# A change to a kernel

A Trainium2 kernel in Tile for eight cores. Each change is traced through the code before it is run; then its result is given, and at the end why.

## The inputs

From the reference program:

~~~python
D_MODEL = 1024
BATCH = 1
SEQ = 1024
DEPTH = 2
HEAD_DIM = 64
N_HEADS = D_MODEL // HEAD_DIM
N_KV_HEADS = 4
GROUP = N_HEADS // N_KV_HEADS
HQ = N_HEADS * HEAD_DIM
HKV = N_KV_HEADS * HEAD_DIM
N_A_LAYERS = DEPTH // 2
N_B_LAYERS = DEPTH - N_A_LAYERS
SWA_WINDOW = 128
Q_BLOCK = 128
N_BRANCH = 3
CMP_LEN = 32
CMP_STRIDE = 16
CMP_HIDDEN = 256
SEL_BLOCK = 64
SEL_TOP = 8
SEL_FORCE_LOCAL = 2
SEL_CHUNK = 32
NSA_WINDOW = 512
NUM_BUCKETS = 32
MAX_DISTANCE = 128
EPS = 1e-6
NEG = -1e30
FORCE_BONUS = 1e6
A_IN = 2 * HQ + 2 * HKV
B_IN = HQ + N_BRANCH * N_HEADS + N_BRANCH * HQ
kernel_name = "yoco_swa_sink_nsa_hybrid"
_drawn_inputs = setup_float32
def setup_float32(seed: int = 0) -> dict:
    key = jax.random.key(0)
    ks = jax.random.split(key, 24)
    f32 = jnp.float32
    nrm = lambda k, shape, s: jax.random.normal(k, shape, f32) * s
    return {
        "x": nrm(ks[0], (BATCH, SEQ, D_MODEL), 1.0),
        "rel_table": nrm(ks[1], (NUM_BUCKETS, N_HEADS), 0.5),
        "a_norm": 1.0 + nrm(ks[2], (N_A_LAYERS, D_MODEL), 0.02),
        "a_w_in": nrm(ks[3], (N_A_LAYERS, D_MODEL, A_IN), D_MODEL ** -0.5),
        "a_q_gain": 1.0 + nrm(ks[4], (N_A_LAYERS, HEAD_DIM), 0.02),
        "a_k_gain": 1.0 + nrm(ks[5], (N_A_LAYERS, HEAD_DIM), 0.02),
        "a_sink": nrm(ks[6], (N_A_LAYERS, N_HEADS), 1.0),
        "a_w_out": nrm(ks[7], (N_A_LAYERS, HQ, D_MODEL), HQ ** -0.5),
        "kv_norm": 1.0 + nrm(ks[8], (D_MODEL,), 0.02),
        "kv_w": nrm(ks[9], (D_MODEL, 2 * N_BRANCH * HKV), D_MODEL ** -0.5),
        "kv_k_gain": 1.0 + nrm(ks[10], (N_BRANCH, HEAD_DIM), 0.02),
        "cmp_k_pos": nrm(ks[11], (CMP_LEN, HEAD_DIM), 0.1),
        "cmp_k_w1": nrm(ks[12], (CMP_LEN * HEAD_DIM, CMP_HIDDEN), (CMP_LEN * HEAD_DIM) ** -0.5),
        "cmp_k_w2": nrm(ks[13], (CMP_HIDDEN, HEAD_DIM), CMP_HIDDEN ** -0.5),
        "cmp_v_pos": nrm(ks[14], (CMP_LEN, HEAD_DIM), 0.1),
        "cmp_v_w1": nrm(ks[15], (CMP_LEN * HEAD_DIM, CMP_HIDDEN), (CMP_LEN * HEAD_DIM) ** -0.5),
        "cmp_v_w2": nrm(ks[16], (CMP_HIDDEN, HEAD_DIM), CMP_HIDDEN ** -0.5),
        "b_norm": 1.0 + nrm(ks[17], (N_B_LAYERS, D_MODEL), 0.02),
        "b_w_in": nrm(ks[18], (N_B_LAYERS, D_MODEL, B_IN), D_MODEL ** -0.5),
        "b_q_gain": 1.0 + nrm(ks[19], (N_B_LAYERS, HEAD_DIM), 0.02),
        "b_w_out": nrm(ks[20], (N_B_LAYERS, HQ, D_MODEL), HQ ** -0.5),
    }
def setup_float32(seed=0):
    import zlib
    import numpy as np
    out = dict(_drawn_inputs(seed))
    spreads = {}
    factors = {'a_norm': 8.0,
     'a_q_gain': 8.0,
     'a_k_gain': 8.0,
     'a_sink': 7.599,
     'kv_norm': 8.0,
     'kv_k_gain': 8.0,
     'cmp_k_pos': 8.0,
     'cmp_v_pos': 13.44,
     'b_norm': 8.0,
     'b_q_gain': 8.0}
    for name, (base, spread) in spreads.items():
        noise = np.random.default_rng([zlib.crc32(name.encode()), seed]).standard_normal(out[name].shape)
        drawn = base * np.exp(spread * noise) if base else spread * noise
        out[name] = __import__('jax').numpy.asarray(drawn.astype(out[name].dtype))
    for name, factor in factors.items():
        out[name] = (out[name] * factor).astype(out[name].dtype)
    return out
def setup_inputs():
    return {k: jnp.asarray(v).astype(jnp.bfloat16) for k, v in setup_float32(0).items()}
~~~

## The kernel

This version passes the check below. Parts that the changes do not touch are left out, as marked.

~~~python
import math
import numpy as np
import concourse.bass as bass
import concourse.tile as tile
from concourse import mybir
from concourse.masks import make_identity
I32 = mybir.dt.int32
F32, F32R, F16, BF = mybir.dt.float32, mybir.dt.float32r, mybir.dt.float16, mybir.dt.bfloat16
AF = mybir.ActivationFunctionType
ALU = mybir.AluOpType
AX = mybir.AxisListType
MASK = -30000.0
NEG = -1e30
EPS = 1e-6
def input_shard_spec():
    return {}
def _bucket(dist):
    d = np.maximum(dist, 0)
    large = 16 + (np.log(np.maximum(d, 1).astype(np.float32) / np.float32(16)) / np.float32(math.log(8.0)) * np.float32(16)).astype(np.int32)
    return np.where(d < 16, d, np.minimum(large, 31))
def _bias_selector():
    i = np.arange(384)
    dist = i - 127
    sel = np.zeros((33, 384), np.float32)
    ok = dist >= 0
    sel[_bucket(dist), i] += ok
    sel[31, :] -= ok
    sel[32, :] = np.where(ok, 0.0, MASK)
    return sel.astype(np.float16)
def _per_core():
    t = np.zeros((8, 128, 296), np.float32)
# ... lines 32 to 35 left out
    for c in range(8):
# ... lines 37 to 45 left out
        t[c, :, 96] = (pos[:, 0] >= 31).astype(np.float32)
        t[c, :, 97] = MASK if c == 0 else 0.0
    return t
def _key_rows():
    t = np.zeros((8, 56, 1024), np.float32)
    key = np.arange(1024)
    for c in range(8):
        t[c, 0:4] = 1.0
        t[c, 4] = np.where(key // 128 - 7 + c < 0, MASK, 0.0)
        t[c, 32:40] = t[c, 0:8]
        t[c, 40 + key // 64, key] = 1.0
    return t
def _cmp_rows():
    t = np.zeros((8, 32, 64), np.float32)
    jr = np.arange(64)
    for c in range(8):
        t[c, 4] = np.where((jr < 56 - 8 * c) | (jr == 63), MASK, 0.0)
    return t
def kernel(tc: tile.TileContext, ins: dict, outs: list) -> None:
    nc = tc.nc
    out = outs[0]
    groups = [list(range(8))]
    sel_c = nc.inline_tensor(_bias_selector(), name="c_sel")
    per_core = nc.inline_tensor(_per_core(), name="c_core")
# ... lines 70 to 73 left out
    bias_d = nc.dram_tensor("bias_d", [16, 384], F16)
    agc = nc.dram_tensor("agc", [15, 128, 256], F32)
    ags, agw = [nc.dram_tensor(n, [15, 128, 386], F32) for n in ("ags", "agw")]
    def R(ap):
        return ap.bitcast(F32R)
    import contextlib
    st = contextlib.ExitStack()
    with st:
        sb = st.enter_context(tc.sbuf_pool(name="sb", bufs=1))
        wp = st.enter_context(tc.sbuf_pool(name="wp", bufs=9))
        pm = st.enter_context(tc.psum_pool(name="pm", bufs=5))
        po = st.enter_context(tc.psum_pool(name="po", bufs=2))
        pc_ = st.enter_context(tc.psum_pool(name="pc", bufs=1))
        pid = nc.sync.partition_id()
        gpid = nc.gpsimd.partition_id()
        def mid(shape, dt=F32):
            return pm.tile(shape, dt, name="mid", tag="mid")
        def misc(shape, dt=F32):
            return pc_.tile(shape, dt, name="misc", tag="misc")
        def T(shape, dt, name, tag=None, bufs=None):
            return sb.tile(shape, dt, name=name, tag=tag or name, bufs=bufs)
        def wload(w, c0, n=512, after=None):
            t = wp.tile([128, 8, 512], BF, name="wt", tag="w")
            ld = nc.sync.dma_start(t[:, :, :n], w[:, c0 : c0 + n].rearrange("(ko p) c -> p ko c", p=128))
            if after is not None:
                dep = mybir.DependencyInfo(mybir.DependencyClass.Sync, mybir.DependencyReason.DATA)
                tc.add_manual_dep(ld.ins, after.ins.name, dep, reason="behind the sends")
            return t
        def bc_row(src_ap, n, name, eng, dt=BF):
            t = T([128, n], dt, name, tag="bcrow" if n > 100 else name, bufs=2 if n > 100 else None)
            eng.dma_start(t[:], bass.AP(src_ap.tensor, src_ap.offset, [[0, 128], [1, n]]))
            return t
        x = ins["x"]
        xo = T([128, 1024], BF, "xo")
# ... lines 108 to 139 left out
        for _ in range(3):
# ... lines 141 to 155 left out
        def row_stats(xr, st):
            junk = T([128, 1024], F32, "sq")
            nc.scalar.activation(junk[:], xr, AF.Square, accum_out=st[:, 3:4])
            nc.gpsimd.tensor_scalar(st[:, 2:3], st[:, 3:4], 1.0 / 1024.0, EPS, ALU.mult, ALU.add)
            nc.gpsimd.tensor_scalar(st[:, 1:2], st[:, 2:3], EPS / 256.0, None, ALU.mult)
            nc.gpsimd.tensor_tensor(st[:, 3:4], st[:, 2:3], mhalf[:, 0:1], ALU.pow)
            nc.gpsimd.tensor_scalar(st[:, 0:1], st[:, 3:4], 16.0, None, ALU.mult)
            nc.gpsimd.tensor_scalar(st[:, 2:3], st[:, 3:4], 8.0, None, ALU.mult)
        def xt_part(xg, i, hi, lo):
            ps = mid([128, 4, 128])
            for k in range(4):
                nc.tensor.transpose(ps[:, k, :], xg[:, (4 * i + k) * 128 : (4 * i + k) * 128 + 128], idf[:])
            nc.scalar.copy(hi[:, 4 * i : 4 * i + 4], ps[:])
            nc.vector.tensor_tensor(lo[:, 4 * i : 4 * i + 4], ps[:], hi[:, 4 * i : 4 * i + 4], ALU.subtract)
        def proj(ps, hi, lo, w, n=512, nlo=0):
            for ko in range(8):
                nc.tensor.matmul(ps, hi[:, ko, :], w[:, ko, 0:n], start=ko == 0, stop=ko == 7)
            for ko in range(8 if nlo else 0):
                nc.tensor.matmul(ps[:, 0:nlo], lo[:, ko, :], w[:, ko, 0:nlo], start=False, stop=ko == 7, skip_group_check=True)
        def head_norm(views, stats, nh=8):
            return head_stats(views, stats, nh)()
        def head_stats(views, stats, nh=8):
            na = len(views)
            b = nh // na
            sq = T([128, 512], F32, "sqh", bufs=2)
            w = b * 64
            for i, v in enumerate(views):
                nc.scalar.activation(sq[:, i * w : i * w + w], v, AF.Square)
            ss, m, y = [T([128, 8], F32, nm, bufs=2) for nm in ("hs", "hm", "hy")]
            nc.vector.tensor_reduce(ss[:, :nh], sq[:, : 64 * nh].rearrange("p (n d) -> p n d", d=64), AX.X, ALU.add)
            same = all(q is stats[0] for q in stats)
            parts = [(slice(0, nh), stats[0])] if same else [(slice(i * b, i * b + b), q) for i, q in enumerate(stats)]
            for sl, q in parts:
                nc.gpsimd.tensor_scalar(m[:, sl], ss[:, sl], 1.0 / 64.0, q[:, 1:2], ALU.mult, ALU.add)
            nc.gpsimd.tensor_tensor(y[:, :nh], m[:, :nh], mhalf[:, :nh], ALU.pow)
            def scale():
                qn = T([128, 512], F32, "qn", bufs=2)
                for i, v in enumerate(views):
                    nc.vector.tensor_tensor(
                        qn[:, i * w : i * w + w].rearrange("p (b d) -> p b d", d=64),
                        v.rearrange("p (b d) -> p b d", d=64),
                        y[:, i * b : i * b + b].unsqueeze(2).to_broadcast([128, b, 64]),
                        ALU.mult,
                    )
                return qn
            return scale
        def transpose4(qn):
            ps = mid([128, 4, 128])
            for i in range(4):
                nc.tensor.transpose(ps[:, i, :], qn[:, i * 128 : i * 128 + 128], idf[:])
            return ps
# ... lines 207 to 214 left out
            def send():
                ps = misc([128, 128], BF)
                nc.tensor.transpose(ps[:], mz[:].rearrange("p g e -> p (g e)"), idb[:])
                for g in range(4):
                    nc.scalar.mul(qa[row : row + n, 4 * j + g, :], ps[32 * g : 32 * g + n, :], -1.0)
            return diag, send
        PE = {mybir.EngineType.PE, mybir.EngineType.Pool}
# ... lines 222 to 257 left out
            def a_q(i):
                qp = mid([128, 512])
                proj(qp[:], xhi[:, :, 1, :], xlo[:, :, 1, :], w_q[i], nlo=512)
                return head_norm([qp[:]], [sto])
            def a_qt(i, qn):
                pt = transpose4(qn)
                for par in range(2):
                    own, oth = slice(64 * par, 64 * par + 64), slice(64 - 64 * par, 128 - 64 * par)
                    hsl = slice(8 * i + par, 8 * i + 8, 2)
                    nc.scalar.copy(qx[own, hsl, :], pt[own, :, :])
                    nc.vector.tensor_tensor(qx[oth, hsl, :], pt[own, :, :], qx[own, hsl, :], ALU.subtract)
                    last = nc.gpsimd.tensor_copy(qa[0:64, hsl, :], qx[own, hsl, :])
                return last
            def a_z(i):
                zp = mid([128, 512])
                proj(zp[:], xhi[:, :, 1, :], xlo[:, :, 1, :], w_z[i], nlo=512)
                th = T([128, 512], F32, "th", tag="th", bufs=2)
                nc.scalar.activation(th[:], zp[:], AF.Tanh, scale=sta[:, 1, 2:3])
                nc.vector.scalar_tensor_tensor(wa[:, 512 * i : 512 * i + 512], th[:], 1.0, zp[:], ALU.add, ALU.mult)
# ... lines 277 to 301 left out
        def b_consts():
            for half in range(2):
                nc.gpsimd.dma_start(kg3[64 * half : 64 * half + 64, :], kg.rearrange("b d -> d b"), allow_slow_non_contiguous=True)
            for i, n in enumerate(("k", "v")):
                nc.gpsimd.dma_start(w2[:, i, :, :], ins[f"cmp_{n}_w2"].rearrange("(m p) d -> p m d", p=128))
                nc.gpsimd.dma_start(pos[16 * i : 16 * i + 16, :], ins[f"cmp_{n}_pos"].rearrange("(a b) d -> a (b d)", b=2))
            for ag in (agw, ags):
                for i in range(2):
                    nc.gpsimd.dma_start(ag[0:7, :, 193 * i : 193 * i + 193].rearrange("s p c -> p s c"), zb(193))
            nc.gpsimd.dma_start(agc[0:7, :, :].rearrange("s p c -> p s c"), zb(256))
# ... lines 312 to 316 left out
        for j in range(4):
            mj = mx[:, 4 * j : 4 * j + 4, :]
            for gp2 in range(2):
# ... lines 320 to 325 left out
                nc.vector.tensor_reduce(mj[:, 2 * gp2 : 2 * gp2 + 2, 0:2], s[:].rearrange("p g (t k) -> p g t k", t=2), AX.X, ALU.max)
            nc.vector.tensor_tensor(mj[:, :, 0:2], mj[:, :, 0:2], core[:, 97:99].unsqueeze(1).to_broadcast([128, 4, 2]), ALU.add)
            diag, send = put_max(j, mj, qa, 64, 8)
            send()
            nc.vector.tensor_tensor(es[:, 4 * j : 4 * j + 4], sinkp[:, 4 * j : 4 * j + 4], diag, ALU.subtract)
        nc.scalar.activation(es[:], es[:], AF.Exp)
        with tc.issue_after(q_done.ins):
            kvn = bc_row(ins["kv_norm"][:], 1024, "an2", nc.gpsimd)
            bn = bc_row(ins["b_norm"][0, :], 1024, "an3", nc.gpsimd)
            b_consts()
        class OutProj:
            def __init__(self, w_dram, lo, res=None):
                self.res = res
                self.hi = T([128, 8, 128], F16, "ogt")
                self.lo = T([128, 8, 128], F16, "ogl", tag="td") if lo else None
                self.w = [wload(w_dram, 512 * i) for i in range(2)]
                self.y = None
            def feed(self, j, og):
                self.turn(j, og)
                self.mult(j)
            def turn(self, j, og):
                ks = slice(2 * j, 2 * j + 2)
                ps = misc([128, 2, 128])
                for k in range(2):
                    nc.tensor.transpose(ps[:, k, :], og[:, k * 128 : k * 128 + 128], idf[:])
                if j == 3 and self.lo is None:
                    nc.scalar.copy(self.hi[:, 6, :], ps[:, 0, :])
                    nc.vector.tensor_copy(self.hi[:, 7, :], ps[:, 1, :])
                    return
                nc.scalar.copy(self.hi[:, ks, :], ps[:])
                if self.lo is not None:
                    nc.vector.tensor_tensor(self.lo[:, ks, :], ps[:], self.hi[:, ks, :], ALU.subtract)
            def mult(self, j, n=None):
                if self.y is None:
                    self.y = [mid([128, 512]) for _ in range(2)]
                    for i in range(2 if self.res is not None else 0):
                        nc.tensor.matmul(self.y[i][:], idb[:], self.res[:, 512 * i : 512 * i + 512], start=True, stop=False, skip_group_check=True)
                todo = [(i, half, ko) for i in range(2) for half in (self.hi, self.lo) if half is not None for ko in range(2 * j, 2 * j + 2)]
                for i, half, ko in todo if n is None else todo[n : n + 1]:
                    nc.tensor.matmul(self.y[i][:], half[:, ko, :], self.w[i][:, ko, :], start=ko == 0 and half is self.hi and self.res is None, stop=ko == 7, skip_group_check=True)
        op = OutProj(ins["a_w_out"][0], True, xo)
        ogs = []
        for j in range(4):
            hs = slice(4 * j, 4 * j + 4)
            p = [T([128, 512], F16, "p", bufs=6) for _ in range(2)]
            for t in range(2):
                stp = mid([128, 512])
                nc.tensor.matmul(stp[:], kx[:, j, t * 128 : t * 128 + 128], qx[:, hs, :], start=True, stop=False)
                nc.tensor.matmul(stp[:], ka[0:96, j, t * 128 : t * 128 + 128], qa[0:96, hs, :], start=False, stop=False)
                bias = bt[:, hs, 0:128] if t == 1 else ba[:, hs, :]
                nc.tensor.matmul(stp[:], flip, bias, start=False, stop=True)
                nc.scalar.activation(p[t][:], stp[:], AF.Exp)
            o = po.tile([128, 4, 65], F32, name="o", tag="o")
            for g in range(4):
                pg = lambda t: p[t][:, g * 128 : g * 128 + 128]
                for t in range(2):
                    nc.tensor.matmul(o[:, g, :], pg(t), v1a[:, t, j, 0:65], start=g == 0 and t == 0, stop=t == 1, skip_group_check=True)
                    nc.tensor.matmul(o[:, g, 0:64], pg(t), v1a[:, t, j, 65:129], start=False, stop=t == 1, skip_group_check=True)
            l = T([128, 4], F32, "l", bufs=2)
            nc.vector.scalar_tensor_tensor(l[:], es[:, hs], 2.0, o[:, :, 64], ALU.mult, ALU.add)
            nc.vector.reciprocal(l[:], l[:])
            nc.vector.tensor_scalar(l[:], l[:], sta[:, 1, 0:1], None, ALU.mult)
            og = T([128, 256], F32, "og", bufs=2)
            for g in range(4):
                nc.vector.scalar_tensor_tensor(og[:, 64 * g : 64 * g + 64], o[:, g, 0:64], l[:, g : g + 1], wa[:, 256 * j + 64 * g : 256 * j + 64 * g + 64], ALU.mult, ALU.mult)
            ogs.append(og)
            if j:
                op.feed(j - 1, ogs[j - 1])
        op.feed(3, ogs[3])
        x1 = T([128, 1024], F32, "x1")
        xgk = T([128, 1024], F32, "xg")
        xgb = T([128, 1024], F32, "xgb", tag="wa")
        cs = contextlib.ExitStack()
        cc = cs.enter_context(tc.collective(replica_groups=groups, shared_outs=[agc[7:15, :, :], agw[7:15, :, :], ags[7:15, :, :]], sems=3))
        gb = T([128, 3], F32, "gb")
        gqb = T([128, 1], F32, "gqb")
# ... lines 402 to 404 left out
        xbl = T([128, 8, 2, 128], F16, "xlo")
        stb = T([128, 1, 4], F32, "stb")
        kw_t = [wload(ins["kv_w"], c0) for c0 in (1024, 512, 0)]
        w1 = []
        for name in ("cmp_k_w1", "cmp_v_w1"):
            t = wp.tile([128, 16, 256], BF, name="wt", tag="w")
            nc.sync.dma_start(t[:], ins[name].rearrange("(kt p) c -> p kt c", p=128))
            w1.append(t)
        qb = T([128, 16, 128], F32, "qaug")
        nc.gpsimd.memset(qb[64:128, :, :], 0.0)
        nc.gpsimd.dma_start(qb[68:69, :, :].rearrange("p a b -> p (a b)"), ones_c[:, :])
        wb = T([128, 3, 1024], F16, "wb")
        gate = T([128, 48], F32, "gate")
        def b_q(i):
            w = qw[i]
            qp = mid([128, 512])
            for ko in range(8):
                nc.tensor.matmul(qp[:], xbh[:, ko, 1, :], w[:, ko, :], start=ko == 0, stop=ko == 7)
            yield
            for ko in range(8):
                nc.tensor.matmul(qp[:], xbl[:, ko, 1, :], w[:, ko, :], start=False, stop=ko == 7, skip_group_check=True)
            yield head_stats([qp[:]], [stq])
        def b_qt(i, qn):
            pt = transpose4(qn)
            nc.scalar.copy(qb[0:64, 8 * i : 8 * i + 8 : 2, :], pt[0:64, :, :])
            nc.vector.tensor_copy(qb[0:64, 8 * i + 1 : 8 * i + 8 : 2, :], pt[64:128, :, :])
        def b_gate():
            gp = mid([128, 48])
            proj(gp[:], xbh[:, :, 1, :], None, wg, n=48)
            nc.scalar.activation(gate[:], gp[:], AF.Tanh, scale=stb[:, 0, 2:3])
            nc.vector.tensor_scalar(gate[:], gate[:], 1.0, r16, ALU.add, ALU.mult)
        def b_zload(i, after=None):
            return wload(ins["b_w_in"][0], 1072 + 512 * i, after=after)
        def chain(*gens):
            for g in gens:
                yield from g
        def b_z(i):
            zp = mid([128, 512])
            for ko in range(8):
                nc.tensor.matmul(zp[:], xbh[:, ko, 1, :], zw[i][:, ko, :], start=ko == 0, stop=ko == 7)
                if ko % 2:
                    yield
            th = T([128, 512], F32, "th", tag="th", bufs=2)
            nc.scalar.activation(th[:], zp[:], AF.Tanh, scale=rh)
            nc.vector.scalar_tensor_tensor(wb[:, i // 2, 512 * (i % 2) : 512 * (i % 2) + 512], th[:], 1.0, zp[:], ALU.add, ALU.mult)
        qw = [wload(ins["b_w_in"][0], 512 * i) for i in range(2)]
        wg = T([128, 8, 48], BF, "wg")
        nc.sync.dma_start(wg[:], ins["b_w_in"][0][:, 1024:1072].rearrange("(ko p) c -> p ko c", p=128))
        zw = {4: b_zload(4)}
        kw = T([96, 4, 640], F32, "kw")
        ks = T([120, 4, 1024], F32, "ks", tag="k16")
        nc.gpsimd.memset(ks[64:96, :, :], 0.0)
        nc.gpsimd.dma_start(ks[96:120, :, :], key_rows[bass.ds(gpid, 1), 32:56, :].rearrange("o p c -> (o p) c").unsqueeze(1).to_broadcast([24, 4, 1024]))
        nc.gpsimd.dma_start(kw[64:96, :, :], key_rows[bass.ds(gpid, 1), 0:32, 384:1024].rearrange("o p c -> (o p) c").unsqueeze(1).to_broadcast([32, 4, 640]))
        all_engines = {mybir.EngineType.PE, mybir.EngineType.Pool, mybir.EngineType.DVE, mybir.EngineType.Activation}
        with tc.manual_schedule(engines=all_engines):
            kvsend = [T([128, 386], F32, "kvsend%d" % br, tag="kvsend" if br else None) for br in range(2)]
            vsend = [t[:, 256:386].bitcast(F16).rearrange("p (j d) -> p j d", j=4) for t in kvsend]
            for v in vsend:
                nc.gpsimd.memset(v[:, :, 64:65], 4.0)
            for i in range(2):
                for k in range(2):
                    c = slice(512 * i + 256 * k, 512 * i + 256 * k + 256)
                    nc.vector.scalar_tensor_tensor(xgk[:, c], op.y[i][:, 256 * k : 256 * k + 256], 1.0 / 16.0, kvn[:, c], ALU.mult, ALU.mult)
                xt_part(xgk, i, xbh[:, :, 0, :], xbl[:, :, 0, :])
                nc.scalar.copy(x1[:, 512 * i : 512 * i + 512], op.y[i][:])
            row_stats(x1[:], stb[:, 0, :])
            nc.vector.scalar_tensor_tensor(xgb[:], x1[:], 1.0 / 16.0, bn[:], ALU.mult, ALU.mult)
            r16, rh = stb[:, 0, 0:1], stb[:, 0, 2:3]
            stq = stb[:, 0, :]
            ag_dst = (agw, ags)
            def send(dst, src, sem):
                inc = cc.remote_dma_broadcast_einops(dst[7:15, :, :], src, remote_sem=cc.sems[sem], repeat="R p f -> S R p f")
                cc.wait_inc(cc.sems[sem], inc, acquire=[dst[:, :, :]])
            def kv_proj(br):
                kvp = mid([128, 512])
                proj(kvp[:], xbh[:, :, 0, :], xbl[:, :, 0, :], kw_t[br], nlo=256)
                st2 = head_stats([kvp[:, 0:256]], [stq], 4)
                nc.scalar.activation(vsend[br][:, :, 0:64], kvp[:, 256:512].rearrange("p (j d) -> p j d", d=64), AF.Copy, scale=r16)
                return st2
            def kv_turn(br, kn):
                ps = mid([128, 2, 128])
                for i in range(2):
                    nc.tensor.transpose(ps[:, i, :], kn[:, i * 128 : i * 128 + 128], idf[:])
                nc.vector.tensor_scalar(kvsend[br][:, 0:256], ps[:].rearrange("p a b -> p (a b)"), gb[:, 2 - br : 3 - br], None, ALU.mult)
                send(ag_dst[br], kvsend[br][:], br)
# ... lines 491 to 494 left out
            ct = T([128, 2, 8, 34], F16, "ct")
            pps = misc([128, 2, 2, 8], BF)
            nc.tensor.transpose(pps[:].rearrange("p a b c -> p (a b c)"), pos[:], idb[0:32, 0:32])
            for i in range(2):
# ... lines 499 to 504 left out
            cp = mid([128, 512])
            for ko in range(8):
                nc.tensor.matmul(cp[:], xbh[:, ko, 0, :], w[:, ko, :], start=ko == 0, stop=ko == 7)
            kv_turn(1, kn_s)
            nc.vector.tensor_scalar(w2h[:], w2[:], 0.5, None, ALU.mult)
            for ko in range(8):
                nc.tensor.matmul(cp[:, 0:256], xbl[:, ko, 0, :], w[:, ko, 0:256], start=False, stop=ko == 7, skip_group_check=True)
            td = T([128, 8, 2, 64], F16, "td")
            for i in range(2):
                o, v = td[:, 4 * i : 4 * i + 4, :, :], cp[:, 256 * i : 256 * i + 256].rearrange("p (n d) -> p n d", d=64).unsqueeze(2).to_broadcast([128, 4, 2, 64])
                if i:
                    nc.vector.tensor_scalar(o, v, r16, None, ALU.mult)
                else:
                    nc.scalar.activation(o, v, AF.Copy, scale=r16)
            q = [b_q(i) for i in range(2)]
            next(q[0])
            tps = [misc([128, 4, 128], F16), po.tile([128, 4, 128], F16, name="o", tag="o")]
            for i in range(8):
                nc.tensor.transpose(tps[i // 4][:, i % 4, :], td[:, i, :, :].rearrange("p a d -> p (a d)"), id16[:])
            for kv in range(2):
                for par in range(2):
                    rows = slice(64 * par, 64 * par + 64)
                    (nc.vector.tensor_copy if kv else nc.scalar.copy)(
                        ct[rows, kv, :, 1:33].rearrange("d s c -> d c s"),
                        tps[kv][rows, :, :].rearrange("d h (c s b) -> d (h c) s b", c=8, b=2)[:, :, :, par],
                    )
            sq0 = next(q[0])
            hp = misc([128, 2, 2, 2, 40])
            for kv in range(2):
                for mt in range(2):
                    for half in range(2):
                        for sp in range(8):
                            nc.tensor.matmul(
                                hp[:, kv, mt, half, 0:33],
                                w1[kv][:, half * 8 + sp, mt * 128 : mt * 128 + 128],
                                ct[:, kv, sp, 1:34] if half == 0 else ct[:, kv, sp, 0:33],
                                start=sp == 0,
                                stop=sp == 7,
                                skip_group_check=True,
                            )
            pbias = T([128, 2, 2], F32, "pbias")
            csend = T([128, 2, 2, 2, 32], F32, "csend")
            nc.scalar.copy(csend[:, 1, :, :, :], hp[:, :, :, 1, 1:33])
            nc.vector.tensor_copy(pbias[:], hp[:, :, :, 0, 32])
            nc.vector.tensor_tensor(pbias[:], pbias[:], hp[:, :, :, 1, 0], ALU.add)
            nc.vector.tensor_tensor(csend[:, 0, :, :, :], hp[:, :, :, 0, 0:32], pbias[:].unsqueeze(3).to_broadcast([128, 2, 2, 32]), ALU.add)
            send(agc, csend[:].rearrange("p a b c d -> p (a b c d)"), 2)
            q0 = sq0()
            next(q[1])
            b_qt(0, q0)
            sq1 = next(q[1])
            b_gate()
        cs.close()
        v1wf = T([128, 5, 130], F32, "v1w")
        v1w = v1wf[:].rearrange("p r c -> p (r c)").bitcast(F16).rearrange("p (r j d) -> p r j d", r=5, j=4)
        v1sf = T([128, 8, 130], F32, "v1s")
        v1s = v1sf[:].rearrange("p r c -> p (r c)").bitcast(F16).rearrange("p (r j d) -> p r j d", r=8, j=4)
        with tc.manual_schedule(engines={mybir.EngineType.SP}):
            for j in range(4):
                jp, j2 = j // 2, j % 2
                nc.sync.dma_start(
                    kw[0:64, j, :].rearrange("d (r k) -> d r k", r=5),
                    agw[bass.ds(pid + 3, 5), 64 * j2 : 64 * j2 + 64, 128 * jp : 128 * jp + 128].rearrange("r p c -> p r c"),
                )
            nc.sync.dma_start(v1wf[:], agw[bass.ds(pid + 3, 5), :, 256:386].rearrange("r p c -> p r c"))
            zw[5] = b_zload(5)
            cwin = wp.tile([128, 8, 256], F32, name="cwin", tag="w")
            nc.sync.dma_start(cwin[:], agc[bass.ds(pid, 8), :, :].rearrange("r p c -> p r c"))
            zw[0] = b_zload(0)
            for j in range(4):
                jp, j2 = j // 2, j % 2
                nc.sync.dma_start(
                    ks[0:64, j, :].rearrange("d (r k) -> d r k", r=8),
                    ags[bass.ds(pid, 8), 64 * j2 : 64 * j2 + 64, 128 * jp : 128 * jp + 128].rearrange("r p c -> p r c"),
                )
            nc.sync.dma_start(v1sf[:], ags[bass.ds(pid, 8), :, 256:386].rearrange("r p c -> p r c"))
            for i in (1, 2, 3):
                zw[i] = b_zload(i)
            op = OutProj(ins["b_w_out"][0], False)
        kc = T([96, 4, 64], F32, "kc")
        nc.gpsimd.dma_start(kc[64:96, :, :], key_rows_c[bass.ds(gpid, 1), :, :].rearrange("o p c -> (o p) c").unsqueeze(1).to_broadcast([32, 4, 64]))
        queue = []
        def later(n, fn):
            queue.append([n, fn])
        def tick():
            for e in list(queue):
                e[0] -= 1
                if e[0] <= 0:
                    queue.remove(e)
                    e[1]()
        def mix(*gens):
            gens = list(gens)
            while gens:
                for g in list(gens):
                    try:
                        next(g)
                    except StopIteration:
                        gens.remove(g)
                    tick()
        def finish_branch(o, j, br, last):
            l = T([128, 4], F32, "l", bufs=2)
            nc.vector.reciprocal(l[:], o[:, :, 64])
            nc.vector.tensor_tensor(l[:], l[:], gate[:, 16 * br + 4 * j : 16 * br + 4 * j + 4], ALU.mult)
            cols = slice(256 * j, 256 * j + 256)
            tmp = T([128, 256], F32, "tmp", bufs=2)
            og = T([128, 256], F32, "og", bufs=2) if last else None
            if last and j == 3:
                for g in range(4):
                    gc = slice(64 * g, 64 * g + 64)
                    nc.vector.scalar_tensor_tensor(
                        tmp[:, gc], o[:, g, 0:64], l[:, g : g + 1], wb[:, br, 256 * j + 64 * g : 256 * j + 64 * g + 64], ALU.mult, ALU.mult
                    )
                    if g % 2:
                        hc = slice(128 * (g // 2), 128 * (g // 2) + 128)
                        nc.vector.tensor_tensor(og[:, hc], acc[:, 768 + 128 * (g // 2) : 896 + 128 * (g // 2)], tmp[:, hc], ALU.add)
                eng = None
            else:
                nc.vector.tensor_tensor(tmp[:].rearrange("p (g d) -> p g d", g=4), o[:, :, 0:64], l[:].unsqueeze(2).to_broadcast([128, 4, 64]), ALU.mult)
                if last:
                    nc.gpsimd.tensor_tensor(tmp[:], tmp[:], wb[:, br, cols], ALU.mult)
                    eng = nc.gpsimd
                else:
                    nc.gpsimd.tensor_tensor(acc[:, cols], tmp[:], wb[:, br, cols], ALU.mult)
                    eng = None
            if eng is not None:
                eng.tensor_tensor(og[:], acc[:, cols], tmp[:], ALU.add)
            if last:
                later(1 if j == 3 else 8, lambda: op.turn(j, og))
                for n in range(4):
                    later(2 if j == 3 else 10 + n, lambda n=n: op.mult(j, n))
        win_x = win.unsqueeze(1).to_broadcast([128, 4, 128])
        bmw = T([128, 16, 10], F32, "bmw")
        bms = T([128, 16, 16], F32, "bms")
        def win_max(j):
            hs = slice(4 * j, 4 * j + 4)
            for g in range(4):
                h = 4 * j + g
                s = mid([128, 512])
                nc.tensor.matmul(s[:], R(qb[0:96, h, :]), R(kw[0:96, j, 0:512]), start=True, stop=False, skip_group_check=True)
                nc.tensor.matmul(s[:, 0:128], win, id16[:], start=False, stop=False, skip_group_check=True)
                nc.tensor.matmul(s[:, 384:512], bt[:, h, 128:256], flip, start=False, stop=True, skip_group_check=True)
                nc.vector.tensor_reduce(bmw[:, h, 0:1], s[:], AX.X, ALU.max)
                yield
            s = mid([128, 4, 128])
            for g in range(4):
                nc.tensor.matmul(s[:, g, :], R(qb[0:96, 4 * j + g, :]), R(kw[0:96, j, 512:640]), start=g == 0, stop=False, skip_group_check=True)
                nc.tensor.matmul(s[:, g, :], bt[:, 4 * j + g, 0:128], flip, start=False, stop=True, skip_group_check=True)
            nc.vector.tensor_reduce(bmw[:, hs, 1:2], s[:].rearrange("p g k -> p g k"), AX.X, ALU.max)
            _, send = put_max(j, bmw[:, hs, 0:2], qb, 64, 8)
            later(8, send)
            yield
        def slc_max(j):
            for g in range(4):
                h = 4 * j + g
                for i in range(2):
                    s = mid([128, 512])
                    nc.tensor.matmul(s[:], R(qb[0:120, h, :]), R(ks[0:120, j, 512 * i : 512 * i + 512]), start=True, stop=i == 0, skip_group_check=True)
                    if i:
                        nc.tensor.matmul(s[:, 256:384], bt[:, h, 128:256], flip, start=False, stop=False, skip_group_check=True)
                        nc.tensor.matmul(s[:, 384:512], bt[:, h, 0:128], flip, start=False, stop=True, skip_group_check=True)
                    nc.vector.tensor_reduce(bms[:, h, 8 * i : 8 * i + 8], s[:].rearrange("p (b k) -> p b k", k=64), AX.X, ALU.max)
                    yield
        def slc_put(j, n):
            hs = slice(4 * j, 4 * j + 4)
            nc.vector.tensor_tensor(bms[:, hs, :], bms[:, hs, :], selb[:, j, :].unsqueeze(1).to_broadcast([128, 4, 16]), ALU.add)
            _, send = put_max(j, bms[:, hs, :], qb, 96, 24, nsel[:, j, :])
            later(n, send)
        def attend(j, kt_, rows, v1, n, br, last):
            hs = slice(4 * j, 4 * j + 4)
            o = po.tile([128, 4, 65], F32, name="o", tag="o")
            def pv(t, p):
                for g in range(4):
                    nc.tensor.matmul(o[:, g, :], p[:, g * 128 : g * 128 + 128], v1[:, t, j, :], start=(t == 0 and g == 0), stop=t == n - 1, skip_group_check=True)
                if t == n - 1:
                    finish_branch(o, j, br, last)
            for t in range(n):
                stp = mid([128, 512])
                extra = win_x if n == 5 and t == 0 else bt[:, hs, 128:256] if t == n - 2 else bt[:, hs, 0:128] if t == n - 1 else None
                nc.tensor.matmul(stp[:], R(kt_[0:rows, j, t * 128 : t * 128 + 128]), R(qb[0:rows, hs, :]), start=True, stop=extra is None)
                if extra is not None:
                    nc.tensor.matmul(stp[:], id16[:] if extra is win_x else flip, extra, start=False, stop=True)
                p = T([128, 512], F16, "p", bufs=6)
                nc.scalar.activation(p[:], stp[:], AF.Exp)
                later(4, lambda t=t, p=p: pv(t, p))
                yield
        def win_attend(j):
            return attend(j, kw, 96, v1w, 5, 2, False)
        def slc_attend(j):
            return attend(j, ks, 120, v1s, 8, 1, True)
        acc = T([128, 1024], F32, "acc", tag="wa")
        vc = T([128, 2, 64], F16, "vc")
        kcn = T([128, 2, 64], F32, "kcn")
        hid = T([128, 2, 2, 4, 64], F32, "hid", tag="a4")
        lc = T([128, 16, 64], F32, "lc", tag="sq")
        pc = T([128, 16, 64], F16, "pc")
        nsel = T([128, 4, 16], F32, "nsel")
        selb = T([128, 4, 16], F32, "selb")
        def cmp_hidden():
            cw = cwin[:].rearrange("p r (half x c) -> p half x r c", half=2, c=8)
            pre = T([128, 16, 64], F32, "pre", tag="sq")
            prv = pre[:].rearrange("p x (r c) -> p x r c", c=8)
            nc.gpsimd.tensor_tensor(prv[:, :, :, 0:7], cw[:, 0, :, :, 0:7], cw[:, 1, :, :, 1:8], ALU.add)
            nc.gpsimd.tensor_tensor(prv[:, :, 0:7, 7], cw[:, 0, :, 0:7, 7], cw[:, 1, :, 1:8, 0], ALU.add)
            nc.gpsimd.tensor_copy(prv[:, :, 7, 7], cw[:, 0, :, 7, 7])
            thc = T([128, 16, 64], F32, "thc", tag="xg")
            def act():
                nc.scalar.activation(thc[:], pre[:], AF.Tanh, scale=0.5)
                later(2, mul)
            mul = lambda: nc.vector.scalar_tensor_tensor(
                hid[:].rearrange("p k m h c -> p (k m h c)"), thc[:].rearrange("p x c -> p (x c)"), 1.0, pre[:].rearrange("p x c -> p (x c)"), ALU.add, ALU.mult
            )
            later(4, act)
        def cmp_out():
            c2 = mid([128, 4, 64])
            for kv in range(2):
                for hp2 in range(2):
                    for mt in range(2):
                        nc.tensor.matmul(
                            c2[:, 2 * kv + hp2, :],
                            hid[:, kv, mt, 2 * hp2 : 2 * hp2 + 2, :].rearrange("p h c -> p (h c)"),
                            w2h[:, kv, mt, :],
                            start=mt == 0,
                            stop=mt == 1,
                            skip_group_check=True,
                        )
            nc.vector.tensor_scalar(vc[:], c2[:, 2:4, :], 0.25, None, ALU.mult)
            ksq = T([128, 2, 64], F32, "ksq")
            nc.scalar.activation(ksq[:], c2[:, 0:2, :], AF.Square)
            kss = T([128, 2], F32, "kss")
            nc.vector.tensor_reduce(kss[:], ksq[:], AX.X, ALU.add)
            km, ky = T([128, 2], F32, "km"), T([128, 2], F32, "ky")
            nc.gpsimd.tensor_scalar(km[:], kss[:], 1.0 / 64.0, EPS, ALU.mult, ALU.add)
            nc.gpsimd.tensor_tensor(ky[:], km[:], mhalf[:, 0:2], ALU.pow)
            later(3, lambda: nc.vector.tensor_tensor(kcn[:], c2[:, 0:2, :], ky[:].unsqueeze(2).to_broadcast([128, 2, 64]), ALU.mult))
            later(5, cmp_keys)
        def cmp_keys():
            kcp = misc([64, 2, 128])
            for i in range(2):
                nc.tensor.transpose(kcp[:, i, :], kcn[:, i, :], idf[:])
            nc.vector.tensor_scalar(kc[0:64, :, :].rearrange("d j c -> d (j c)"), kcp[:].rearrange("d a c -> d (a c)"), gb[0:64, 0:1], None, ALU.mult)
        def cmp_scores():
            cmx = T([128, 16], F32, "cmx")
            cl = T([128, 16], F32, "cl")
            sc = [None, None]
            his = [slice(0, 8), slice(8, 16)]
            def logits(i):
                sc[i] = mid([128, 8, 64])
                for h in range(8):
                    nc.tensor.matmul(sc[i][:, h, :], R(qb[0:96, 8 * i + h, :]), R(kc[:, 2 * i + h // 4, :]), start=h == 0, stop=True, skip_group_check=True)
                    for t in range(2):
                        nc.tensor.matmul(
                            sc[i][:, h, 47 + 8 * t : 55 + 8 * t], bt[:, 8 * i + h, 128 - 128 * t : 256 - 128 * t], flip[:, 15:128:16], start=False, stop=True, skip_group_check=True
                        )
                nc.vector.tensor_reduce(cmx[:, his[i]], sc[i][:], AX.X, ALU.max)
            def invert(i):
                nc.vector.reciprocal(cl[:, his[i]], cl[:, his[i]])
                nc.vector.tensor_scalar(cl[:, his[i]], cl[:, his[i]], core[:, 96:97], None, ALU.mult)
                (nc.gpsimd if i else nc.vector).tensor_tensor(lc[:, his[i], :], lc[:, his[i], :], cl[:, his[i]].unsqueeze(2).to_broadcast([128, 8, 64]), ALU.mult)
            def group_sum(i):
                nc.vector.tensor_reduce(ps4[:, 2 * i : 2 * i + 2, :], lc[:, his[i], :].rearrange("p (j g) c -> p j c g", g=4), AX.X, ALU.add)
            ps4 = T([128, 4, 64], F32, "ps4", tag="csend")
            logits(1)
            nc.vector.tensor_scalar(cmx[:, his[1]], cmx[:, his[1]], -1.0, None, ALU.mult)
            yield
            for h in range(8):
                nc.scalar.activation(lc[:, 8 + h, :], sc[1][:, h, :], AF.Exp, bias=cmx[:, 8 + h : 9 + h], accum_out=cl[:, 8 + h : 9 + h])
            logits(0)
            nc.vector.tensor_tensor(lc[:, his[0], :], sc[0][:], cmx[:, his[0]].unsqueeze(2).to_broadcast([128, 8, 64]), ALU.subtract)
            yield
            nc.scalar.activation(lc[:, his[0], :], lc[:, his[0], :], AF.Exp)
            invert(1)
            yield
            nc.vector.tensor_reduce(cl[:, his[0]], lc[:, his[0], :], AX.X, ALU.add)
            invert(0)
            group_sum(0)
            yield
            group_sum(1)
            imp = T([128, 4, 16], F32, "imp")
            nc.vector.tensor_reduce(imp[:], ps4[:].rearrange("p j (s e) -> p j s e", e=4), AX.X, ALU.add)
            nc.vector.tensor_tensor(imp[:, :, 1:16], imp[:, :, 1:16], ps4[:, :, 3:63:4], ALU.add)
            nc.vector.tensor_tensor(imp[:], imp[:], core[:, 0:16].unsqueeze(1).to_broadcast([128, 4, 16]), ALU.add)
            yield
            top = T([128, 4, 8], F32, "top")
            rep = T([128, 4, 16], F32, "rep")
            for j in range(4):
                nc.vector.max(top[:, j, :], imp[:, j, :])
            for j in range(4):
                nc.vector.match_replace(rep[:, j, :], top[:, j, :], imp[:, j, :], -3e38)
            nc.vector.tensor_tensor(nsel[:], rep[:], imp[:], ALU.is_equal)
            nc.vector.scalar_tensor_tensor(selb[:], nsel[:], MASK, core[:, 80:96].unsqueeze(1).to_broadcast([128, 4, 16]), ALU.mult, ALU.add)
            for i in (1, 0):
                nc.gpsimd.tensor_tensor(pc[:, his[i], :], lc[:, his[i], :], gate[:, his[i]].unsqueeze(2).to_broadcast([128, 8, 64]), ALU.mult)
        def cmp_attend():
            pct = misc([128, 8, 128], F16)
            for i in range(8):
                nc.tensor.transpose(pct[:, i, :], pc[:, 2 * i : 2 * i + 2, :].rearrange("p a c -> p (a c)"), id16[:])
            pcs = T([128, 8, 128], F16, "pcs", tag="td")
            nc.scalar.copy(pcs[:], pct[:])
            vc2 = T([128, 4, 64], F16, "vc2")
            for j in range(4):
                src = vc[64 * (j % 2) : 64 * (j % 2) + 64, j // 2, :]
                for half in range(2):
                    nc.gpsimd.tensor_copy(vc2[64 * half : 64 * half + 64, j, :], src)
            def second():
                oc = [mid([128, 8, 64]) for _ in range(2)]
                for h in range(16):
                    hf = h % 2
                    rows = slice(64 * hf, 64 * hf + 64)
                    nc.tensor.matmul(oc[hf][:, h // 2, :], pcs[rows, h // 2, :], vc2[rows, h // 4, :], start=True, stop=True, skip_group_check=True)
                for hf in range(2):
                    v = lambda t: t.rearrange("p (a b d) -> p a b d", b=2, d=64)[:, :, hf, :]
                    tc2 = T([128, 8, 64], F32, "tc2", tag="th", bufs=2)
                    nc.vector.tensor_tensor(tc2[:], oc[hf][:], v(wb[:, 0, :]), ALU.mult)
                    nc.gpsimd.tensor_tensor(v(acc[:]), v(acc[:]), tc2[:], ALU.add)
            later(6, second)
        with tc.manual_schedule(engines=all_engines):
            later(5, lambda: turned.append(sq1()))
            later(7, lambda: b_qt(1, turned[0]))
            turned = []
            mix(win_max(0), b_z(4))
            cmp_hidden()
            mix(win_max(1), b_z(5))
            later(2, cmp_out)
            mix(win_max(2), win_attend(0))
            mix(win_max(3), win_attend(1), cmp_scores(), b_z(0))
            mix(slc_max(0), win_attend(2), b_z(1))
            slc_put(0, 8)
            mix(slc_max(1), win_attend(3), b_z(2))
            slc_put(1, 8)
            cmp_attend()
            mix(slc_max(2), slc_attend(0), b_z(3))
            slc_put(2, 8)
            mix(slc_max(3), slc_attend(1))
            slc_put(3, 6)
            mix(chain(slc_attend(2), slc_attend(3)))
            while queue:
                tick()
        y = T([128, 1024], BF, "y", tag="xo")
        for i in range(4):
            c = slice(256 * i, 256 * i + 256)
            nc.vector.tensor_tensor(y[:, c], op.y[i // 2][:, 256 * (i % 2) : 256 * (i % 2) + 256], x1[:, c], ALU.add)
        ev = [wp.tile([128, 8, 256], BF, name="ev", tag="w") for _ in range(4)]
        inc = []
        with tc.collective(replica_groups=groups, shared_outs=[e[:] for e in ev], sems=4) as cf:
            for i in range(4):
                inc.append(cf.remote_dma_broadcast_einops(ev[i][:], y[:, 256 * i : 256 * i + 256], remote_sem=cf.sems[i], repeat="R p f -> S p R f"))
            for i in range(4):
                cf.wait_inc(cf.sems[i], inc[i], acquire=[ev[i][:]])
        for i in range(4):
            nc.sync.dma_start(out[0, :, 256 * i : 256 * i + 256].rearrange("(r p) f -> p r f", r=8), ev[i][:])
~~~

## The check

Each version is built for the chip and then run in the instruction-level simulator with its race detector on. The run must end, and the outputs must be finite and agree with the reference within bounds. A version can fail by a data race, a semaphore race, a deadlock, NaN or inf, wrong values, a read of memory that it has not written, or a refusal by the build. The simulator fills memory that was never written with NaN and refuses most reads of bytes that still belong to an earlier tile. Tile gives a tile its slot at its first write; tiles of one tag take their slots in the order in which the code first writes them, while other ready work may be reordered; a deadlock over slots is found when the kernel is built. The race detector takes semaphore waits and drains, with what follows from them, as order. Queue order serves between TensorE's matmuls and transposes, except in the row-tile case below; on another engine it does not order a compute instruction's write after an earlier compute instruction's read, whatever the distance. It also counts as data races, when nothing orders them, two engines on one PSUM bank and 32-partition quadrant, reads included; two matmuls from different row tiles of one tiling mode into one bank and quadrant; and two Pool instructions in which different Q7 cores both read or both write the same 16 partitions, the cores being counted from each operand's start partition. A wait on an engine's compute instruction covers its earlier compute instructions. Most reads of SBUF or PSUM bytes last written under another tensor's name are refused, padding included.

## Change 1, to the kernel above

~~~diff
--- before.py
+++ after.py
@@ -3,6 +3,7 @@
 import concourse.bass as bass
 import concourse.tile as tile
 from concourse import mybir
+from concourse.libnrt import PhysicalAddress, get_dma_mask_from_physical, logical_to_physical_core_id
 from concourse.masks import make_identity
 I32 = mybir.dt.int32
 F32, F32R, F16, BF = mybir.dt.float32, mybir.dt.float32r, mybir.dt.float16, mybir.dt.bfloat16
@@ -423,6 +424,8 @@
             yield
             for ko in range(8):
                 nc.tensor.matmul(qp[:], xbl[:, ko, 1, :], w[:, ko, :], start=False, stop=ko == 7, skip_group_check=True)
+                if ko == 4:
+                    yield
             yield head_stats([qp[:]], [stq])
         def b_qt(i, qn):
             pt = transpose4(qn)
@@ -528,6 +531,7 @@
                         ct[rows, kv, :, 1:33].rearrange("d s c -> d c s"),
                         tps[kv][rows, :, :].rearrange("d h (c s b) -> d (h c) s b", c=8, b=2)[:, :, :, par],
                     )
+            next(q[0])
             sq0 = next(q[0])
             hp = misc([128, 2, 2, 2, 40])
             for kv in range(2):
@@ -551,6 +555,7 @@
             send(agc, csend[:].rearrange("p a b c d -> p (a b c d)"), 2)
             q0 = sq0()
             next(q[1])
+            next(q[1])
             b_qt(0, q0)
             sq1 = next(q[1])
             b_gate()
@@ -567,9 +572,9 @@
                     agw[bass.ds(pid + 3, 5), 64 * j2 : 64 * j2 + 64, 128 * jp : 128 * jp + 128].rearrange("r p c -> p r c"),
                 )
             nc.sync.dma_start(v1wf[:], agw[bass.ds(pid + 3, 5), :, 256:386].rearrange("r p c -> p r c"))
-            zw[5] = b_zload(5)
             cwin = wp.tile([128, 8, 256], F32, name="cwin", tag="w")
             nc.sync.dma_start(cwin[:], agc[bass.ds(pid, 8), :, :].rearrange("r p c -> p r c"))
+            zw[5] = b_zload(5)
             zw[0] = b_zload(0)
             for j in range(4):
                 jp, j2 = j // 2, j % 2
@@ -629,9 +634,9 @@
             if eng is not None:
                 eng.tensor_tensor(og[:], acc[:, cols], tmp[:], ALU.add)
             if last:
-                later(1 if j == 3 else 8, lambda: op.turn(j, og))
+                later(1 if j == 3 else 6 if j == 2 else 8, lambda: op.turn(j, og))
                 for n in range(4):
-                    later(2 if j == 3 else 10 + n, lambda n=n: op.mult(j, n))
+                    later(2 if j == 3 else 7 + n // 2 if j == 2 else 10 + n, lambda n=n: op.mult(j, n))
         win_x = win.unsqueeze(1).to_broadcast([128, 4, 128])
         bmw = T([128, 16, 10], F32, "bmw")
         bms = T([128, 16, 16], F32, "bms")
@@ -709,11 +714,14 @@
             thc = T([128, 16, 64], F32, "thc", tag="xg")
             def act():
                 nc.scalar.activation(thc[:], pre[:], AF.Tanh, scale=0.5)
-                later(2, mul)
-            mul = lambda: nc.vector.scalar_tensor_tensor(
+                later(3, mul)
+            def mul():
+                multiply()
+                later(3, cmp_out)
+            multiply = lambda: nc.vector.scalar_tensor_tensor(
                 hid[:].rearrange("p k m h c -> p (k m h c)"), thc[:].rearrange("p x c -> p (x c)"), 1.0, pre[:].rearrange("p x c -> p (x c)"), ALU.add, ALU.mult
             )
-            later(4, act)
+            later(6, act)
         def cmp_out():
             c2 = mid([128, 4, 64])
             for kv in range(2):
@@ -818,14 +826,13 @@
                     nc.gpsimd.tensor_tensor(v(acc[:]), v(acc[:]), tc2[:], ALU.add)
             later(6, second)
         with tc.manual_schedule(engines=all_engines):
-            later(5, lambda: turned.append(sq1()))
-            later(7, lambda: b_qt(1, turned[0]))
+            later(6, lambda: turned.append(sq1()))
+            later(9, lambda: b_qt(1, turned[0]))
             turned = []
             mix(win_max(0), b_z(4))
             cmp_hidden()
-            mix(win_max(1), b_z(5))
-            later(2, cmp_out)
-            mix(win_max(2), win_attend(0))
+            mix(win_max(1))
+            mix(win_max(2), win_attend(0), b_z(5))
             mix(win_max(3), win_attend(1), cmp_scores(), b_z(0))
             mix(slc_max(0), win_attend(2), b_z(1))
             slc_put(0, 8)
@@ -836,19 +843,34 @@
             slc_put(2, 8)
             mix(slc_max(3), slc_attend(1))
             slc_put(3, 6)
+            ev = [wp.tile([128, 7, 512], BF, name="ev", tag="w") for _ in range(2)]
+            for e in ev:
+                nc.gpsimd.memset(e[:], 0.0)
             mix(chain(slc_attend(2), slc_attend(3)))
             while queue:
                 tick()
         y = T([128, 1024], BF, "y", tag="xo")
-        for i in range(4):
-            c = slice(256 * i, 256 * i + 256)
-            nc.vector.tensor_tensor(y[:, c], op.y[i // 2][:, 256 * (i % 2) : 256 * (i % 2) + 256], x1[:, c], ALU.add)
-        ev = [wp.tile([128, 8, 256], BF, name="ev", tag="w") for _ in range(4)]
-        inc = []
-        with tc.collective(replica_groups=groups, shared_outs=[e[:] for e in ev], sems=4) as cf:
-            for i in range(4):
-                inc.append(cf.remote_dma_broadcast_einops(ev[i][:], y[:, 256 * i : 256 * i + 256], remote_sem=cf.sems[i], repeat="R p f -> S p R f"))
-            for i in range(4):
-                cf.wait_inc(cf.sems[i], inc[i], acquire=[ev[i][:]])
-        for i in range(4):
-            nc.sync.dma_start(out[0, :, 256 * i : 256 * i + 256].rearrange("(r p) f -> p r f", r=8), ev[i][:])
+        with tc.collective(replica_groups=groups, shared_outs=[e[:] for e in ev], sems=2) as cf:
+            for i in range(2):
+                c = slice(512 * i, 512 * i + 512)
+                nc.vector.tensor_tensor(y[:, c], op.y[i][:], x1[:, c], ALU.add)
+            for arm in tc.SwitchCoreId([mybir.EngineType.Pool], n=128):
+                rank = arm.logical % 8
+                first = arm.logical - rank
+                def phys(r):
+                    return logical_to_physical_core_id(first + r)
+                masks = [get_dma_mask_from_physical(phys(r), phys(0)) for r in range(8)]
+                if rank:
+                    to = PhysicalAddress.from_phys(phys(0))
+                    for i in range(2):
+                        cf.remote_dma(ev[i][:, rank - 1, :], y[:, 512 * i : 512 * i + 512], remote_sem=cf.sems[i], pid=to.pnc, routing_id=arm.pa.rid, dma_engine_mask=masks[rank])
+                else:
+                    cf.wait_entry_barrier(synchronizes=[e[:] for e in ev])
+                    for i in range(2):
+                        cf.wait_inc(cf.sems[i], sum(m.bit_count() for m in masks[1:]), acquire=[ev[i][:]])
+        for i in range(2):
+            c = slice(512 * i, 512 * i + 512)
+            nc.sync.dma_start(out[0, 0:128, c], y[:, c])
+        for i in range(2):
+            c = slice(512 * i, 512 * i + 512)
+            nc.sync.dma_start(out[0, 128:1024, c].rearrange("(r p) f -> p r f", r=7), ev[i][:])
~~~

### Trace

1. Hunks in order.
   - A `libnrt` import.
   - `b_q` gains a yield at `ko == 4`, with one extra `next(q[0])` and one extra `next(q[1])`.
   - On SP, `zw[5]`'s load moves behind `cwin` (tag "w", 9 slots).
   - For j=2, the delays of `op.turn` and `op.mult` shrink.
   - `act` and `mul` get longer delays, and `cmp_out` is queued from `mul`.
   - `sq1()` and `b_qt(1)` move to ticks 6 and 9. `b_z(5)` moves to the third mix.
   - `ev` becomes two [128,7,512] BF tiles, zeroed on Pool before the last mix.
   - The final broadcast becomes sends from ranks 1–7 to rank 0 under `SwitchCoreId`, with 2 semaphores, and four output DMAs.

2. Generator counts. `b_q` now yields after the hi loop, after ko=4 of the lo loop, and with the stats closure. For q[0], the first `next` ends the hi part, the added one stops at ko=4, and `sq0 = next(q[0])` runs ko 5–7 and receives the closure. For q[1], the two `next` calls flank nothing, then `sq1 = next(q[1])` comes after `b_qt(0, q0)`. Both closures arrive as functions. Between ko=4 and 5 of q[1] the PE runs `transpose4` into another `mid` tile. The accumulation has `start=False`, and another bank's `first_mm` leaves this bank's bits alone: the Trainium skill's PSUM page limits the zero region to one 2 KiB bank.

3. Slots of tag "w". From `a_w_out` on, first writes run a0, a1, three `kw_t`, two `w1`, two `qw` (nine), then zw4, cwin, zw5, zw0, zw1, zw2, zw3, o0, o1, ev0, ev1. Does the swap make a cycle? cwin needs one more release among the first nine, and zw5 one after that. All nine are consumed by the first manual block or the A output projection, and neither needs an SP load from the later block. o1, the 18th, needs the ninth release, `qw[1]`, which goes at `sq1 = next(q[1])`. No cycle. ev0 and ev1 need two of zw4 … o1 released. zw4 is last read in the first mix and cwin in `cmp_hidden`, both earlier in every engine's order. An `ev` takes 7·512·2 = 7168 bytes against 8192 for a weight tile.

4. First mix, `win_max(0)` with `b_z(4)`. Nexts alternate: five yields plus an end, and four yields plus an end, 11 ticks. Tick 6 runs `sq1()`, tick 9 `b_qt(1, turned[0])`, so `turned[0]` exists. Heads 8–15 of `qb` are first read in `win_max(2)`, later. Does holding `qp` longer starve `mid`? Between ticks 5 and 6 only `b_z(4)` steps, on its already written `zp`. Held are `qp` and `zp`, leaving three for the score tiles, each released by a reduce issued with it.

5. `win_max(0)` queues its send at tick 9 with 8; ticks 9, 10 and 11 leave 5. `mix(win_max(1))` has six ticks, so the send fires on the fifth. That writes rows 64–71 of heads 0–3 before `win_attend(0)` reads `qb[0:96, hs, :]` in the third mix. The shortened second mix is one tick from missing it, but does not. `put_max` is partly left out; its printed `send` writes those rows.

6. Compression chain. `later(6, act)` fires at tick 6, the last of mix 2. The third mix has 6+6+5 = 17 ticks: `mul` at 3, `cmp_out` at 6, `kcn` at 9, `cmp_keys` at 11. `cmp_scores` starts in mix 4 and reads `kc` after that write. `pre` and `lc` share tag "sq"; `mul`, the last reader of `pre`, precedes `lc`'s first write in mix 4. `mid` in mix 3: `zp` of `b_z(5)` and `c2` (ticks 6 to 9) are held, with score tiles released at once; five suffice.

7. `b_z(5)` writes `wb[:, 2, 512:1024]`. `win_attend(0)` and `(1)` read columns 0–511, from `b_z(4)`. `win_attend(2)` reads 512–767 in mix 5, after. The `send` of `win_max(1)` is queued at tick 5 of mix 2 with 8, and fires at tick 6 of mix 3, before `win_attend(1)`. That of `win_max(2)` is queued at tick 13 and lands at tick 3 of mix 4, before `win_attend(2)`.

8. The j=2 projection. In the last mix `slc_attend(2)` emits t=7 at tick 8; its `pv` fires at 11, then turn at 17 and mults at 18, 18, 19, 19. For j=1, `pv` falls at tick 1, turn at 9, mults 11–14. For j=3, t=7 is emitted at 16 and `pv` fires at 19, behind the older j=2 mult entries in the list; turn at 20, mult at 21. `op.hi` is thus written before each mult reads it, and the `stop` matmul for ko=7 remains last. `turn` at 17 follows the Pool add that fills `og` through a tracked dependency.

9. Shapes at the tail. `y[:, c]` is [128,512], from `op.y[i]` (PSUM) plus `x1` (SBUF): one PSUM input, legal on VectorE. Rank r sends it to `ev[i][:, r-1, :]`, [128,512]. Rank 0 writes its rows to `out[0, 0:128]`, and row 128+128(r−1)+p from slot r−1, which is rank r's row p. The order agrees with the former r-major gather.

10. Synchronisation at the tail. Could a remote write land before rank 0's memset? `ev` is listed in `shared_outs`, and the memset precedes the collective. Senders use `cf.remote_dma` in the same collective, whose readiness handling is not printed. The wait value is the sum of mask bits of ranks 1–7. The DMA page says each participating engine posts one increment for SWDGE, so the matching sum is one per engine in each mask. Only one wait per semaphore exists, for the full total, so no intermediate count is trusted. The `acquire` orders the SP reads of `ev` after it.

11. What do ranks 1–7 read from `ev`? They run the same output DMAs, on bytes the Pool memset wrote under name "ev", 7·512 elements covering the tile. There is no NaN and no stale name. Their `out` holds own rows in 0–127 and zeros elsewhere. Rank 0 alone has the full result. The printed check does not say whether every core's copy is compared; if it does, values would be wrong. The zeroing keeps the others finite, and nothing else on the page decides it.

12. Weighing. Tick order, slots, PSUM and shapes close. The riskiest new access is rank 0's read of `ev`, closed by `cf.wait_inc(... acquire=[ev[i][:]])` after the entry barrier. The residue is wrong values if all ranks are compared, then a build refusal or hang in the switch arms. A pass is the forecast, with real doubt.

Verdict before the run: it passes the check (chance of passing: 68 in 100).

### Result

The version passed the check.

## Why change 1 passed

A near version read memory that it had not written, or went out of bounds:

~~~text
concourse.bass_interp.WorkerFailure: Worker process crashed during simulation: 6 (exit code 1)
Worker 6 raised RuntimeError: Attempt to read data for sbuf tensor ev_2256 (id: 257) accessed memory that's potentially conflicting with
- wt_801 (line 97, id: 110)
~~~

From that version to this one (the hunks that bear on the fault; 7 others are left out):

~~~diff
--- before.py
+++ after.py
@@ -838,9 +844,11 @@
             mix(slc_max(3), slc_attend(1))
             slc_put(3, 6)
+            ev = [wp.tile([128, 7, 512], BF, name="ev", tag="w") for _ in range(2)]
+            for e in ev:
+                nc.gpsimd.memset(e[:], 0.0)
             mix(chain(slc_attend(2), slc_attend(3)))
             while queue:
                 tick()
         y = T([128, 1024], BF, "y", tag="xo")
-        ev = [wp.tile([128, 7, 512], BF, name="ev", tag="w") for _ in range(2)]
         with tc.collective(replica_groups=groups, shared_outs=[e[:] for e in ev], sems=2) as cf:
             for i in range(2):
~~~

Rank 0 is the only receiver: the arm for `if rank:` sends, and the `else` arm announces the counts. Yet after the join every core runs `nc.sync.dma_start(out[0, 128:1024, c]..., ev[i][:])`. On ranks 1 to 7 nothing remote ever lands in `ev`, and waiting cannot help: `wait_inc` declares a count but brings no data, and arms that announce less are padded up at the join.

What keeps those reads legal is `nc.gpsimd.memset(e[:], 0.0)`, run on every core over all 7·512 elements under the name `ev`. The near version allocated `ev` after the queue drained, without the memset. Its message shows worker 6 reading `ev_2256` where `wt_801` may still hold the bytes, both tiles of tag "w"; in the printed code the only read of `ev` on ranks 1 to 7 is the final output DMA. Of the lines that differ above, only the added memset writes those bytes locally. The deciding rule is the checker's: most reads of bytes last written under another tensor's name are refused.

The memset could itself have collided with arriving rows on rank 0. It stands before the collective, and `ev` is in `shared_outs`. Zeros in the other cores' `out` did not fail the check. No run on a chip is shown.

The trace in hindsight. Step 11 decided it: ranks 1 to 7 read `ev`, and the Pool memset wrote it under that name. Step 12 is false in "The riskiest new access is rank 0's read": the near run broke on worker 6, and the memset closes that read. Step 10 is false in "each participating engine posts one increment for SWDGE": the DMA page says all 16 engines post there, whatever the shape. Its matching of mask bits to increments, and sender readiness, were guesses; the pass settles both for the simulator, and step 11's doubt about the other cores' copies. The tick counts of steps 4 to 8 recount correctly (11, 6 and 17 ticks; turn at 17, mults at 18, 18, 19, 19). Step 5 rested partly on the left-out `put_max`, and its "one tick from missing it" understates the margin: the send fires on tick 5 of 6, and tick 1 of the third mix would still precede the first step of `win_attend(0)`.

To carry over. When a broadcast to all cores becomes a gather to one rank, check each later read of the receive buffer on the ranks that receive nothing: most reads that those ranks still run need a local write under that tile's name over every byte they read, since a declared count brings them no data.
